# A change to a kernel

A Trainium2 kernel in Tile for eight cores. Each change is traced through the code before it is run; then its result is given, and at the end why.

## The inputs

From the reference program:

~~~python
D_MODEL = 2048
BATCH = 1
SEQ = 256
DEPTH = 1
D_MIX = D_MODEL
A_WIDTH = D_MIX // 2
A_HEADS = 8
A_HEAD_DIM = A_WIDTH // A_HEADS
IDX_HEADS = 16
IDX_DIM = 64
TOPK_MAX = 256
Q_BLOCK = 64
B_WIDTH = D_MIX - A_WIDTH
B_HEADS = 4
B_KEY_WIDTH = B_WIDTH // 2
B_DK = B_KEY_WIDTH // B_HEADS
B_DV = B_WIDTH // B_HEADS
GATE_RANK = 16
GATE_TEMP = 16.0
CHUNK = 64
NUM_BUCKETS = 32
MAX_DISTANCE = 128
EPS = 1e-6
IN_WIDTHS = (A_WIDTH, A_WIDTH, A_WIDTH, A_WIDTH,
             IDX_HEADS * IDX_DIM, IDX_DIM, IDX_HEADS,
             B_KEY_WIDTH, B_KEY_WIDTH, B_WIDTH, B_WIDTH,
             GATE_RANK)
IN_COLS = sum(IN_WIDTHS)
kernel_name = "hymba_dsa_gla_adaln_trunk"
_drawn_inputs = setup_float32
def setup_float32(seed: int = 0) -> dict:
    key = jax.random.key(0)
    ks = jax.random.split(key, 12)
    f32 = jnp.float32
    nrm = lambda k, shape, s: jax.random.normal(k, shape, f32) * s
    return {
        "x": nrm(ks[0], (BATCH, SEQ, D_MODEL), 1.0),
        "c": nrm(ks[1], (BATCH, D_MODEL), 1.0),
        "w_ada": nrm(ks[2], (DEPTH, D_MODEL, 3 * D_MODEL), 0.5 * D_MODEL ** -0.5),
        "b_ada": nrm(ks[3], (DEPTH, 3 * D_MODEL), 0.02),
        "norm_g": 1.0 + nrm(ks[4], (DEPTH, D_MODEL), 0.02),
        "w_in": nrm(ks[5], (DEPTH, D_MODEL, IN_COLS), D_MODEL ** -0.5),
        "w_alpha_up": nrm(ks[6], (DEPTH, GATE_RANK, B_KEY_WIDTH), GATE_RANK ** -0.5),
        "b_alpha": nrm(ks[7], (DEPTH, B_KEY_WIDTH), 0.02),
        "gla_g": 1.0 + nrm(ks[8], (DEPTH, B_DV), 0.02),
        "w_out": nrm(ks[9], (DEPTH, D_MIX, D_MODEL), D_MIX ** -0.5),
        "rel_bias": nrm(ks[10], (NUM_BUCKETS, A_HEADS), 0.5),
        "final_g": 1.0 + nrm(ks[11], (D_MODEL,), 0.02),
    }
def setup_float32(seed=0):
    import zlib
    import numpy as np
    out = dict(_drawn_inputs(seed))
    spreads = {}
    factors = {'b_ada': 3.811,
     'norm_g': 7.565,
     'b_alpha': 30.617,
     'gla_g': 33.376,
     'rel_bias': 3.618,
     'final_g': 8.644}
    for name, (base, spread) in spreads.items():
        noise = np.random.default_rng([zlib.crc32(name.encode()), seed]).standard_normal(out[name].shape)
        drawn = base * np.exp(spread * noise) if base else spread * noise
        out[name] = __import__('jax').numpy.asarray(drawn.astype(out[name].dtype))
    for name, factor in factors.items():
        out[name] = (out[name] * factor).astype(out[name].dtype)
    return out
def setup_inputs():
    return {k: jnp.asarray(v).astype(jnp.bfloat16) for k, v in setup_float32(0).items()}
~~~

## The kernel

This version passes the check below. Parts that the changes do not touch are left out, as marked.

~~~python
import math
import numpy as np
from concourse import bass, mybir
from concourse import libnrt as L
BF = mybir.dt.bfloat16
F32 = mybir.dt.float32
SYNC = mybir.DependencyInfo(mybir.DependencyClass.Sync, mybir.DependencyReason.DATA)
ACT = mybir.ActivationFunctionType
OP = mybir.AluOpType
AX = mybir.AxisListType
GROUPS = [list(range(8))]
EIGHT = ("core_a", "core_b", "hbm")
NEG = -(2.0 ** 100)
TAKEN = -(2.0 ** 127)
# ... lines 15 to 20 stand in the diff
        "w_out": (None, None, EIGHT),
        "rel_bias": (None, EIGHT),
        "final_g": (EIGHT,),
    }
def bucket_bounds():
    d = np.arange(256)
    df = np.maximum(d, 1).astype(np.float32)
    large = 16 + (np.log(df / np.float32(16)) / np.float32(math.log(8.0)) * np.float32(16)).astype(np.int32)
    large = np.minimum(large, 31)
    return np.where(d < 16, d, large)
def onehot_table():
    b = bucket_bounds()
    t = np.zeros((33, 384), np.float32)
    for j in range(383):
        d = 255 - j
        if d >= 0:
            t[b[d], j] = 1.0
        else:
            t[32, j] = 1.0
    return t
def selection_table():
    t = np.zeros((128, 32), np.float32)
    for p in range(128):
        t[p, p % 32] = 1.0
    return t
def head_table():
    t = np.zeros((16, 16), np.float32)
    for c in range(4):
        for e in range(2):
            for g in range(2):
                t[4 * (2 * g + c // 2) + 2 * (c % 2) + e, 4 * c + 2 * g + e] = 1.0
    return t
def causal_table():
    t = np.where(np.arange(256)[None, :] <= np.arange(256)[:, None], 0.0, NEG).astype(np.float32)
    return t.reshape(2, 8, 16, 256).transpose(1, 0, 2, 3).reshape(256, 256).astype(mybir.dt.np(BF))
def decay_table():
    tri = np.zeros((128, 128), np.float32)
    for c in (0, 64):
        tri[c:c + 64, c:c + 64] = -np.triu(np.ones((64, 64)))
    mid, last = tri[:, [31, 95]], tri[:, [63, 127]]
    return np.concatenate([tri - np.repeat(mid, 64, axis=1), last - mid, last, mid], axis=1)
def packed_table():
    t = np.zeros((8, 128, 183), np.float32)
    t[:, :, 0:32] = selection_table()
    t[:, :, 32:166] = decay_table()
    t[:, 0:16, 166:182] = head_table()
    t[0::2, :, 182] = 128.0 ** -0.5
    t[1::2, :, 182] = 1.0
    return t.reshape(1024, 183)
def peer(arm, r):
    phys = L.logical_to_physical_core_id(arm.logical - arm.logical % 8 + r, arm.node_id_4)
    pa = L.PhysicalAddress.from_phys(phys, node_id=arm.node_id_4)
    return dict(pid=pa.pnc, routing_id=pa.rid, dma_engine_mask=L.get_dma_mask_from_physical(arm.pa.phys, phys))
def arrivals(arm, r):
    phys = L.logical_to_physical_core_id(arm.logical - arm.logical % 8 + r, arm.node_id_4)
    return L.get_dma_mask_from_physical(phys, arm.pa.phys).bit_count()
def kernel(tc, ins, outs):
    nc = tc.nc
    with (
        tc.sbuf_pool(name="sb", bufs=1) as sb,
        tc.tile_pool(name="ps", bufs=8, space=bass.MemoryType.PSUM) as ps,
        tc.tile_pool(name="dr", bufs=1, space=bass.MemoryType.DRAM) as dr,
    ):
# ... lines 84 to 90 stand in the diff
    pair = pid // 2
    PE, DVE, ACTE, POOL, SP = (nc.tensor, nc.vector, nc.scalar, nc.gpsimd, nc.sync)
    onehot_d = nc.inline_tensor(onehot_table().astype(mybir.dt.np(BF)), name="onehot_tab")
    pack_d = nc.inline_tensor(packed_table(), name="pack_tab")
    causal_d = nc.inline_tensor(causal_table(), name="causal_tab")
    def bank(name):
        return ps.tile([128, 512], F32, name=name, tag="b")
    def bank16(name):
        return ps.tile([128, 1024], BF, name=name, tag="b")
# ... lines 100 to 112 stand in the diff
    vv = tile("vv", [128, 2, 2, 128], BF)
    gg = tile("gg", [128, 2, 256])
    msk = tile("msk", [32, 256], BF)
    mall = tile("mall", [128, 2, 256], BF)
    ssrow = tile("ssrow", [1, 256])
    ssall = tile("ssall", [2, 256])
    mixb = tile("mixb", [128, 256], BF)
    mixball = tile("mixball", [128, 8, 256], BF)
    mixa = tile("mixa", [128, 2, 128], BF)
# ... lines 122 to 134 stand in the diff
            for r in range(8):
                sent[r] += LINC
            return cc.remote_dma_broadcast_einops(dst, src, remote_sem=sem, local_sem=LOC, **pat)
        def exchange(sem, bufs, sends):
            for arm in tc.SwitchCoreId([E.Pool], n=128):
                me = arm.logical % 8
                n = 0
                for r, dst, src in sends(me):
                    to = peer(arm, r)
                    cc.remote_dma(dst, src, remote_sem=sem, local_sem=LOC, **to)
                    n += to["dma_engine_mask"].bit_count()
                if arm.logical < 8:
                    sent[me] += n
                total = sum(arrivals(arm, s) for s in range(8) for r, _, _ in sends(s) if r == me)
                if total:
                    cc.wait_inc(sem, total, acquire=bufs)
        flow = []
        def paced(inst, depth=3):
# ... lines 153 to 176 stand in the diff
        DVE.memset(ones32[:], 1.0)
        meanw = tile("meanw", [2, 128])
        DVE.memset(meanw[:], 1.0 / 256.0)
        eps = tile("eps", [128, 1])
# ... lines 181 to 322 stand in the diff
        def by_rank(a):
            return a.rearrange("p (t r q) -> p r t q", t=2, r=8)
        ACTE.copy(out=zst[:, :, 0], in_=by_rank(pz[0][:, 0:256]))
        gates["z"] = DVE.tensor_copy(out=zst[:, :, 1], in_=by_rank(pz[1][:, 0:256]))
        ACTE.copy(out=zbst[:, 0], in_=pz[0][:, 0:256])
        DVE.tensor_copy(out=zbst[:, 1], in_=pz[1][:, 0:256])
        def zq_sends(me):
            p, i = me // 2, me % 2
            return [(r, zq[:, p, :], zst[:, r].rearrange("p a b c -> p (a b c)")) for r in range(8)] if i == 0 else []
        def zb_sends(me):
            p, i = me // 2, me % 2
            return [(2 * (2 * (p % 2) + j) + e, zrx[:, p // 2], zbst[:, j])
# ... lines 335 to 364 stand in the diff
        for c in range(4):
            PE.matmul(piw[32 * c:32 * (c + 1), 0:4], lhsT=iwq[:].rearrange("h t q -> h (t q)"), rhs=hsel[:, 4 * c:4 * (c + 1)],
                      start=True, stop=True)
        iwp = tile("iwp", [128, 4])
        DVE.tensor_copy(out=iwp[:], in_=piw[:, 0:4])
        rl = tile("rl", [128, 4, 256])
        acc = tile("acc", [128, 256])
        psc = [bank(f"psc{i}") for i in range(4)]
        for g in range(2):
            for e in range(2):
                PE.matmul(psc[2 * g + e][:, 0:256], lhsT=zq[64 * e:64 * (e + 1), 2 * g:2 * g + 2, :].rearrange("p a b -> p (a b)"),
                          rhs=ikT[64 * e:64 * (e + 1), :], start=True, stop=True)
        DVE.tensor_scalar(acc[:], psc[0][:, 0:256], 0.0, iwp[:, 0:1], OP.max, OP.mult)
        for i in range(1, 4):
            ACTE.activation(rl[:, i, :], psc[i][:, 0:256], ACT.Relu)
            DVE.scalar_tensor_tensor(out=acc[:], in0=rl[:, i, :], scalar=iwp[:, i:i + 1], in1=acc[:], op0=OP.mult, op1=OP.add)
        v_proj(range(2, 4))
        ppre = bank("ppre")
        for t in range(2):
            s = slice(128 * t, 128 * (t + 1))
            PE.matmul(ppre[:, s], lhsT=baT[:, s], rhs=walpha[:], start=(t == 0), stop=False)
            PE.matmul(ppre[:, s], lhsT=ones[0:1, :], rhs=barow[:], start=False, stop=(t == 1))
        v_proj(range(4, 7))
        psel = bank("psel")
        PE.matmul(psel[0:32, 0:256], lhsT=sel, rhs=acc[:], start=True, stop=True)
        la = tile("la", [128, 256])
        lr = tile("lr", [128, 256])
        lm = tile("lm", [128, 256])
        ACTE.activation(la[:], ppre[:, 0:256], ACT.Abs)
        ACTE.activation(la[:], la[:], ACT.Exp, scale=-1.0)
        ACTE.activation(lr[:], ppre[:, 0:256], ACT.Relu, scale=-1.0)
        ACTE.activation(la[:], la[:], ACT.Ln, bias=1.0)
# ... lines 397 to 403 stand in the diff
        work = tile("work", [32, 256])
        top = tile("top", [32, 8, 8])
        DVE.tensor_tensor(work[:], psel[0:32, 0:256], causal[:], OP.add)
        for i in range(8):
            DVE.max(out=top[:, i, :], in_=work[:])
            DVE.match_replace(out=work[:], in_to_replace=top[:, i, :], in_values=work[:], imm_value=TAKEN)
        gates["m"] = DVE.tensor_scalar(msk[:], work[:], TAKEN, NEG, OP.not_equal, OP.mult)
        wo_v = ins["w_out"][0].rearrange("(k p) c -> p k c", p=128)
        for k in (8, 12, 0, 4):
            held = SP.dma_start(out=wo[:, k:k + 4, :], in_=wo_v[:, k:k + 4, :])
            if k == 8:
                after(held, "m")
            paced(held)
        v_proj(range(7, 13))
        pbc = bank("pbc")
        for t in range(2):
            PE.matmul(pbc[:, 134 * t:134 * (t + 1)], lhsT=lm[:, 128 * t:128 * (t + 1)], rhs=ntri, start=True, stop=True)
        v_proj(range(13, 16))
        bc = tile("bc", [128, 2, 134])
        ACTE.copy(out=bc[:], in_=pbc[:, 0:268].rearrange("p (a b) -> p a b", a=2))
        ACTE.copy(out=vst[:], in_=pv[:].rearrange("p (j t) -> p j t", j=2))
        def v_sends(me):
            p, i = me // 2, me % 2
            return [(2 * p + j, vv[:, i, t, :], vst[:, t, 128 * j:128 * (j + 1)]) for j in range(2) for t in range(2)]
        exchange(S_V, [vv[:]], v_sends)
        dd = tile("dd", [128, 2, 128])
        wlm = tile("wlm", [128, 3, 2, 2])
        POOL.tensor_scalar(dd[:], bc[:, :, 0:128], CLAMP, -CLAMP, OP.min, OP.max)
        ACTE.activation(wlm[:].rearrange("p w t c -> p t w c"), bc[:, :, 128:134].rearrange("p t (w c) -> p t w c", w=3), ACT.Exp, scale=1.0 / 16)
        wl = wlm[:].rearrange("p w t c -> p w (t c)")
        ddf = dd[:].rearrange("p a b -> p (a b)")
        eq = tile("eq", [128, 256])
        ek = tile("ek", [128, 256])
        ACTE.activation(ek[:], ddf, ACT.Exp, scale=-1.0 / 16)
        ACTE.activation(eq[:], ddf, ACT.Exp, scale=1.0 / 16, bias=qbias[:, 0:1])
        qt = tile("qt", [128, 256], BF)
        kt = tile("kt", [128, 256], BF)
        POOL.tensor_tensor(kt[:], ek[:], zrx[:, 1], OP.mult)
        POOL.tensor_tensor(qt[:], eq[:], zrx[:, 0], OP.mult)
        px = [bank("px0"), bank("px1")]
        columns(lambda j: (px[j][:, 0:256], True, True), wx, (0, 1), range(16))
        for j in range(2):
            ACTE.activation(xst[:, j, :], px[j][:, 0:256], ACT.Copy, scale=xscale)
        def x_sends(me):
            p, i = me // 2, me % 2
            return [(2 * p + j, qk[:, i, :], xst[:, j, :]) for j in range(2)]
        exchange(S_X, [qk[:]], x_sends)
        pkt = bank16("pkt")
        for t in range(2):
            PE.transpose(pkt[:, 128 * t:128 * (t + 1)], kt[:, 128 * t:128 * (t + 1)], ident[:])
        pat = bank("pat")
        for t in range(2):
            s = slice(128 * t, 128 * (t + 1))
            PE.matmul(pat[:, s], lhsT=kt[:, s], rhs=qt[:, s], start=True, stop=True)
        ktT = tile("ktT", [128, 2, 128], BF)
        atf = tile("atf", [128, 2, 128], BF)
        ACTE.copy(out=ktT[:], in_=pkt[:, 0:256].rearrange("p (a b) -> p a b", a=2))
        ACTE.copy(out=atf[:], in_=pat[:, 0:256].rearrange("p (a b) -> p a b", a=2))
        atm = tile("atm", [128, 2, 128], BF)
        for t in range(2):
            POOL.affine_select(out=atm[:, t, :], in_=atf[:, t, :], pattern=[[1, 128]], compare_op=OP.is_ge, fill=0.0,
                               base=0, channel_multiplier=-1)
        POOL.memset(atm[0:64, :, 64:128], 0.0)
        inc = sum(bcast(mall[:, t, :], msk[16 * t:16 * (t + 1), :], S_M, repeat="R q s -> S (R q) s") for t in range(2))
        cc.wait_inc(S_M, inc, acquire=[mall[:]])
        py = [bank("py0"), bank("py1")]
        sge = tile("sge", [128, 2, 256])
        def silu(j):
            ACTE.activation(sge[:, j, :], py[j][:, 0:256], ACT.Exp, scale=-1.0)
            ACTE.activation(sge[:, j, :], sge[:, j, :], ACT.Ln, bias=1.0)
            ACTE.activation(sge[:, j, :], sge[:, j, :], ACT.Exp, scale=-1.0)
            DVE.tensor_tensor(gg[:, j, :], py[j][:, 0:256], sge[:, j, :], OP.mult)
        y_of = lambda j: (py[j][:, 0:256], True, True)
        columns(y_of, wy, (1,), range(0, 4))
        pu = [bank("pu0"), bank("pu1")]
        uw = tile("uw", [128, 3, 128])
        for j in range(3):
            lo = 64 * (j % 2)
            o = 64 * (j - j % 2)
            PE.matmul(pu[j % 2][:, o:o + 128], lhsT=ktT[lo:lo + 64, j // 2, :], rhs=vv[lo:lo + 64, 1, j // 2, :],
                      start=True, stop=True)
            ACTE.activation(uw[:, j, :], pu[j % 2][:, o:o + 128], ACT.Copy, scale=wl[:, 0, j:j + 1])
        stm = tile("stm", [128, 3, 128], BF)
        for j in range(1, 3):
            DVE.scalar_tensor_tensor(out=uw[:, j, :], in0=uw[:, j - 1, :], scalar=wl[:, 1, j:j + 1],
                                     in1=uw[:, j, :], op0=OP.mult, op1=OP.add)
        DVE.tensor_tensor(stm[:], uw[:], wl[:, 2, 1:4].unsqueeze(2).to_broadcast([128, 3, 128]), OP.mult)
        columns(y_of, wy, (1,), range(4, 16))
        silu(1)
        columns(y_of, wy, (0,), range(0, 4))
        po = bank("po")
        for t in range(2):
            s = slice(128 * t, 128 * (t + 1))
            PE.matmul(po[:, s], lhsT=vv[:, 1, t, :], rhs=atm[:, t, :], start=(t == 0), stop=False)
        for j in (1, 2, 3):
            s = slice(64 * j, 64 * (j + 1))
            PE.matmul(po[:, s], lhsT=stm[:, j - 1, :], rhs=qt[:, s], start=False, stop=(j == 3))
# ... lines 501 to 503 left out
        ACTE.copy(out=gcf[:], in_=glag[:])
        ACTE.activation(osq[:], po[:, 0:256], ACT.Square)
        columns(y_of, wy, (0,), range(4, 8))
        pss = bank("pss")
        PE.matmul(pss[0:1, 0:256], lhsT=ones[:, 0:1], rhs=osq[:], start=True, stop=True)
        ACTE.copy(out=ssrow[:], in_=pss[0:1, 0:256])
        ACTE.activation(osb[:], po[:, 0:256], ACT.Copy, scale=gcf[:, 0:1])
        def s_sends(me):
            p, i = me // 2, me % 2
            return [(2 * p + j, ssall[i:i + 1, :], ssrow[:]) for j in range(2)]
        exchange(S_SS, [ssall[:]], s_sends)
        nmx = tile("nmx", [128, 2])
        sm = tile("sm", [128, 2])
        pr = tile("pr", [128, 384], BF)
        dg = tile("dg", [128, 2, 128], BF)
        pT = tile("pT", [128, 384], BF)
        lsl = [slice(0, 128), slice(128, 384)]
        plg = [bank("plg0"), bank("plg1")]
        for t in range(2):
            n = 128 * (t + 1)
            PE.matmul(plg[t][:, 0:n], lhsT=ident[:], rhs=tb[:, 256 - n:256], start=True, stop=False)
            PE.matmul(plg[t][:, 0:n], lhsT=qk[:, 0, 128 * t:128 * (t + 1)], rhs=qk[:, 1, 0:n], start=False, stop=False)
            PE.matmul(plg[t][:, 0:n], lhsT=ident[:], rhs=mall[:, t, 0:n], start=False, stop=True)
        for t in range(2):
            n = 128 * (t + 1)
            DVE.tensor_reduce(nmx[:, t:t + 1], plg[t][:, 0:n], AX.X, OP.max, negate=True)
            ACTE.activation(pr[:, lsl[t]], plg[t][:, 0:n], ACT.Exp, bias=nmx[:, t:t + 1], accum_out=sm[:, t:t + 1])
        columns(y_of, wy, (0,), range(8, 16))
        silu(0)
        pgt = bank("pgt")
        for k in range(16):
            for h in range(2):
                PE.matmul(pgt[:, h:h + 1], lhsT=wg[:, k, 128 * h:128 * (h + 1)], rhs=cT[:, k:k + 1],
                          start=(k == 0 and h == 0), stop=False)
        for h in range(2):
            PE.matmul(pgt[:, h:h + 1], lhsT=brow[0:1, 2, 128 * h:128 * (h + 1)], rhs=ones[0:1, 0:1],
                      start=False, stop=(h == 1))
        pms = bank("pms")
        PE.matmul(pms[:, 0:256], lhsT=meanw[:], rhs=ssall[:], start=True, stop=True)
        rr = tile("rr", [128, 256])
        ACTE.activation(rr[:], pms[:, 0:256], ACT.Ln, bias=eps[:, 0:1])
        ACTE.activation(rr[:], rr[:], ACT.Exp, scale=-0.5)
        og = tile("og", [128, 256])
        DVE.tensor_tensor(og[:], osb[:], gg[:, 1, :], OP.mult)
        gtc = tile("gtc", [128, 2])
        gdg = tile("gdg", [128, 2, 128], BF)
        ACTE.copy(out=gtc[:], in_=pgt[:, 0:2])
        for t in range(2):
            DVE.reciprocal(sm[:, t:t + 1], sm[:, t:t + 1])
            DVE.tensor_scalar(dg[:, t, :], ident[:], sm[:, t:t + 1], None, OP.mult)
        for h in range(2):
            DVE.tensor_scalar(gdg[:, h, :], ident[:], gtc[:, h:h + 1], None, OP.mult)
        DVE.tensor_tensor(mixb[:], og[:], rr[:], OP.mult)
        cc.wait_inc(S_MB, bcast(mixball[:], mixb[:], S_MB, repeat="R p f -> S p R f"), acquire=[mixball[:]])
        ppt = [bank("ppt0"), bank("ppt1")]
        poa = [bank("poa0"), bank("poa1")]
        for t in range(2):
            n = 128 * (t + 1)
            for b in range(t + 1):
                PE.matmul(ppt[t][:, 128 * b:128 * (b + 1)], lhsT=pr[:, 128 * (t + b):128 * (t + b + 1)], rhs=dg[:, t, :],
                          start=(b == 0), stop=(b == t))
            ACTE.copy(out=pT[:, lsl[t]], in_=ppt[t][:, 0:n])
        pg = bank("pg")
        PE.matmul(pg[:, 0:256], lhsT=ones[:], rhs=gdg[:].rearrange("p a b -> p (a b)"), start=True, stop=False)
        PE.matmul(pg[:, 256:512], lhsT=ones[0:1, :], rhs=fgrow[:], start=False, stop=True)
        gbc = tile("gbc", [128, 256], BF)
        fgb = tile("fgb", [128, 256])
        wog = tile("wog", [128, 16, 256], BF)
        ACTE.copy(out=gbc[:], in_=pg[:, 0:256])
        ACTE.copy(out=fgb[:], in_=pg[:, 256:512])
        def gate(k):
            DVE.tensor_tensor(wog[:, k:k + 4, :], wo[:, k:k + 4, :], gbc[:].unsqueeze(1).to_broadcast([128, 4, 256]), OP.mult)
        for t in range(2):
            for b in range(t + 1):
                PE.matmul(poa[t][:, 0:128], lhsT=vv[:, 0, b, :], rhs=pT[:, 128 * (t + b):128 * (t + b + 1)],
                          start=(b == 0), stop=(b == t))
            DVE.tensor_tensor(mixa[:, t, :], poa[t][:, 0:128], gg[:, 0, 128 * t:128 * (t + 1)], OP.mult)
            sem = (S_MA0, S_MA1)[t]
            cc.wait_inc(sem, bcast(mixaall[t][:], mixa[:, t, :], sem, repeat="R p f -> S p R f"), acquire=[mixaall[t][:]])
        for k in (8, 12, 0, 4):
# ... lines 584 to 590 stand in the diff
        wo_b(0)
        wo_b(1)
        zsq = tile("zsq", [128, 256], BF)
        fs = tile("fs", [128, 2])
        res = tile("res", [128, 2, 2048], BF)
        out_v = out[0].rearrange("(t p) d -> p t d", p=128)
        for t in range(2):
            for r in range(8):
                PE.matmul(pyo[t][:, 0:256], lhsT=mixaall[t][:, r, :], rhs=wog[:, r, :], start=False, stop=(r == 7))
            ACTE.activation(zsq[:], pyo[t][:, 0:256], ACT.Square, accum_out=zssall[t][:, 0:1])
            def q_sends(me):
                return [(0, zssall[t][:, me:me + 1], zssall[t][:, 0:1])] if me else []
            def o_sends(me):
                return [(0, zall[t][:, me], zall[t][:, 0])] if me else []
            exchange((S_Q0, S_Q1)[t], [zssall[t][:]], q_sends)
            DVE.tensor_tensor(zall[t][:, 0, :], pyo[t][:, 0:256], fgb[:], OP.mult)
            exchange((S_O0, S_O1)[t], [zall[t][:]], o_sends)
        for t in range(2):
            DVE.tensor_reduce(fs[:, t:t + 1], zssall[t][:], AX.X, OP.add)
            ACTE.activation(fs[:, t:t + 1], fs[:, t:t + 1], ACT.Ln, scale=1.0 / 2048, bias=eps[:, 0:1])
            ACTE.activation(fs[:, t:t + 1], fs[:, t:t + 1], ACT.Exp, scale=-0.5)
            r_v = res[:, t, :].rearrange("p (r c) -> p r c", r=8)
            DVE.tensor_scalar(r_v[:, 0:6], zall[t][:, 0:6], fs[:, t:t + 1], None, OP.mult)
            ACTE.activation(r_v[:, 6:8], zall[t][:, 6:8], ACT.Copy, scale=fs[:, t:t + 1])
            SP.dma_start(out=out_v[:, t, :], in_=res[:, t, :])
        for arm in tc.SwitchCoreId([E.Pool], n=128):
            cc.wait_inc(LOC, sent[arm.logical % 8], block_collective=True)
~~~

## The check

Each version is built for the chip and then run in the instruction-level simulator with its race detector on. The run must end, and the outputs must be finite and agree with the reference within bounds. A version can fail by a data race, a semaphore race, a deadlock, NaN or inf, wrong values, a read of memory that it has not written, or a refusal by the build. The simulator fills memory that was never written with NaN and refuses most reads of bytes that still belong to an earlier tile. Tile gives a tile its slot at its first write; tiles of one tag take their slots in the order in which the code first writes them, while other ready work may be reordered; a deadlock over slots is found when the kernel is built.

## Change 1, to the kernel above

~~~diff
--- before.py
+++ after.py
@@ -15,6 +15,8 @@
 CLAMP = 16.0 * 80.0
 def input_shard_spec():
     return {
+        "x": (None, None, EIGHT),
+        "norm_g": (None, EIGHT),
         "w_alpha_up": (None, None, ("core_a", "core_b")),
         "b_alpha": (None, ("core_a", "core_b")),
         "gla_g": (None, "hbm"),
@@ -84,7 +86,6 @@
         body(tc, nc, ins, outs[0], sb, ps, dr)
 def body(tc, nc, ins, out, sb, ps, dr):
     pid = nc.sync.partition_id()
-    pid_pe = nc.tensor.partition_id()
     pid_act = nc.scalar.partition_id()
     pid_ve = nc.vector.partition_id()
     par = pid % 2
@@ -100,13 +101,16 @@
     def tile(name, shape, dt=F32):
         return sb.tile(shape, dt, name=name)
     modc = tile("modc", [128, 4])
-    modall = tile("modall", [128, 8, 4])
+    hown = tile("hown", [128, 2, 256], BF)
+    hT = [tile(f"hT{b}", [128, 8, 256], BF) for b in range(2)]
+    ssx = tile("ssx", [128, 2])
+    ssxall = tile("ssxall", [128, 8, 2])
     zst = tile("zst", [128, 8, 2, 2, 16])
     zq = tile("zq", [128, 4, 64])
     zbst = tile("zbst", [128, 2, 256])
     zrx = tile("zrx", [128, 2, 256])
-    wsl = tile("wsl", [128, 2, 112], BF)
-    ws = tile("ws", [128, 8, 224], BF)
+    wsl = tile("wsl", [128, 2, 96], BF)
+    ws = tile("ws", [128, 8, 192], BF)
     xst = tile("xst", [128, 2, 256])
     qk = tile("qk", [128, 2, 256])
     vst = tile("vst", [128, 2, 256], BF)
@@ -122,13 +126,13 @@
     mixaall = [tile(f"mixaall{t}", [128, 8, 128], BF) for t in range(2)]
     zall = [tile(f"zall{t}", [128, 8, 256], BF) for t in range(2)]
     zssall = [tile(f"zssall{t}", [128, 8]) for t in range(2)]
-    shared = [t[:] for t in (modall, ws, zq, zrx, qk, vv, mall, ssall, mixball, *mixaall, *zall, *zssall)]
+    shared = [t[:] for t in (ssxall, *hT, ws, zq, zrx, qk, vv, mall, ssall, mixball, *mixaall, *zall, *zssall)]
     E = mybir.EngineType
     with (
         tc.manual_schedule(engines={E.PE, E.DVE, E.Activation, E.Pool, E.SP}),
-        tc.collective(replica_groups=GROUPS, shared_outs=shared, sems=16) as cc,
+        tc.collective(replica_groups=GROUPS, shared_outs=shared, sems=18) as cc,
     ):
-        (S_WS, S_MOD, S_Z, S_ZB, S_X, S_V, S_M, S_SS, S_MB, S_MA0, S_MA1, S_O0, S_O1, S_Q0, S_Q1, LOC) = cc.sems
+        (S_XS, S_H0, S_H1, S_WS, S_Z, S_ZB, S_X, S_V, S_M, S_SS, S_MB, S_MA0, S_MA1, S_O0, S_O1, S_Q0, S_Q1, LOC) = cc.sems
         sent = {r: 0 for r in range(8)}
         LINC = POOL.remote_dma_broadcast_local_sem_inc
         def bcast(dst, src, sem, **pat):
@@ -153,24 +157,29 @@
             if len(flow) >= depth:
                 tc.add_manual_dep(inst.ins, flow[-depth], SYNC, reason="bounded number of loads in flight")
             flow.append(inst.ins.name)
-        x_sb = tile("x_sb", [128, 2, 2048], BF)
-        x_v = ins["x"][0].rearrange("(t p) d -> p t d", p=128)
-        ACTE.dma_start(out=x_sb[:, 0, :], in_=x_v[:, 0, :])
-        ACTE.dma_start(out=x_sb[:, 1, :], in_=x_v[:, 1, :])
+        x_sb = tile("x_sb", [128, 2, 256], BF)
+        crow = tile("crow", [16, 128], BF)
         brow = tile("brow", [1, 3, 256], BF)
         gcol = tile("gcol", [128, 2], BF)
         onehot = tile("onehot", [33, 384], BF)
         relb = tile("relb", [32, 1], BF)
+        ACTE.dma_start(out=crow[:], in_=ins["c"][0].rearrange("(k p) -> k p", p=128))
+        ACTE.dma_start(out=x_sb[:], in_=ins["x"][0].rearrange("(t p) d -> p t d", p=128))
         ACTE.preload_act_table_set("natural_log_exp_and_others")
-        crow = tile("crow", [16, 128], BF)
-        SP.dma_start(out=crow[:], in_=ins["c"][0].rearrange("(k p) -> k p", p=128))
         w_ada = ins["w_ada"][0].rearrange("(k p) c -> p k c", p=128)
         w_in = ins["w_in"][0].rearrange("(k p) c -> p k c", p=128)
+        w_in_b = ins["w_in"][0].rearrange("(r b p) c -> p b r c", b=2, p=128)
         wss = tile("wss", [128, 16, 2, 256], BF)
         for kk in range(0, 16, 4):
             for j in range(2):
                 paced(SP.dma_start(out=wss[:, kk:kk + 4, j, :],
                                    in_=w_ada[:, kk:kk + 4, bass.ds(pid * 256 + 2048 * j, 256)]), 5)
+            if kk == 0:
+                SP.dma_start(out=brow[:], in_=ins["b_ada"].rearrange("o (j c) -> o j c", j=3)[:, :, bass.ds(pid * 256, 256)])
+            if kk == 4:
+                SP.dma_start(out=gcol[:], in_=ins["norm_g"][0].rearrange("(k p) -> p k", p=128))
+        SP.dma_start(out=wsl[:, :, 0:80], in_=w_in[:, bass.ds(pid * 2, 2), 5120:5200])
+        SP.dma_start(out=wsl[:, :, 80:96], in_=w_in[:, bass.ds(pid * 2, 2), 8272:8288])
         ones = tile("ones", [128, 128], BF)
         DVE.memset(ones[:], 1.0)
         ones32 = tile("ones32", [128, 128])
@@ -181,142 +190,114 @@
         DVE.memset(eps[:], 1e-6)
         qbias = tile("qbias", [128, 1])
         DVE.memset(qbias[:], -0.5 * math.log(128.0))
-        DVE.memset(wsl[:, :, 80:96], 0.0)
         ident = tile("ident", [128, 128], BF)
         POOL.affine_select(out=ident[:], in_=ones[:], pattern=[[-1, 128]], compare_op=OP.is_equal, fill=0.0,
                            base=0, channel_multiplier=1)
         relw = tile("relw", [33, 128], BF)
         POOL.memset(relw[:], NEG)
+        walpha = tile("walpha", [32, 128], BF)
+        POOL.memset(walpha[:], 0.0)
+        ident32 = tile("ident32", [128, 128])
+        DVE.tensor_copy(out=ident32[:], in_=ident[:])
+        sq = tile("sq", [128, 2, 256], BF)
+        for t in range(2):
+            ACTE.activation(sq[:, t, :], x_sb[:, t, :], ACT.Square, accum_out=ssx[:, t:t + 1])
+        cc.wait_inc(S_XS, bcast(ssxall[:], ssx[:], S_XS, repeat="R p f -> S p R f"), acquire=[ssxall[:]])
         for t in range(2):
             POOL.memset(zssall[t][:], 0.0)
             POOL.memset(zall[t][:], 0.0)
-        ident32 = tile("ident32", [128, 128])
-        DVE.tensor_copy(out=ident32[:], in_=ident[:])
         wz, wx, wv, wy, wg, wo = (tile(n, [128, 16, 256], BF) for n in ("wz", "wx", "wv", "wy", "wg", "wo"))
-        def load(dst, src, off, ks=(0, 4, 8, 12)):
+        def load(dst, off, ks=(0, 4, 8, 12)):
             for k in ks:
-                paced(SP.dma_start(out=dst[:, k:k + 4, :], in_=src[:, k:k + 4, bass.ds(off, 256)]))
+                paced(SP.dma_start(out=dst[:, k:k + 4, :], in_=w_in_b[:, k // 8, k % 8:k % 8 + 4, bass.ds(off, 256)]))
         wz_off = pair * 256 + par * 1104 + 4096
-        SP.dma_start(out=wsl[:, :, 0:80], in_=w_in[:, bass.ds(pid * 2, 2), 5120:5200])
-        SP.dma_start(out=wsl[:, :, 96:112], in_=w_in[:, bass.ds(pid * 2, 2), 8272:8288])
-        load(wz, w_in, wz_off, (0, 4))
+        load(wz, wz_off, (0, 4))
         csig = tile("csig", [16, 128])
         ACTE.activation(csig[:], crow[:], ACT.Exp, scale=-1.0)
-        ACTE.dma_start(out=brow[:], in_=ins["b_ada"].rearrange("o (j c) -> o j c", j=3)[:, :, bass.ds(pid_act * 256, 256)])
-        ACTE.dma_start(out=gcol[:], in_=ins["norm_g"][0].rearrange("(k p) -> p k", p=128)[:, bass.ds(pid_act * 2, 2)])
-        ACTE.dma_start(out=relb[:], in_=ins["rel_bias"][:, :])
         DVE.tensor_scalar(csig[:], csig[:], 1.0, None, OP.add)
         DVE.reciprocal(csig[:], csig[:])
         cact_r = tile("cact_r", [16, 128], BF)
         DVE.tensor_tensor(cact_r[:], csig[:], crow[:], OP.mult)
-        sq = tile("sq", [128, 2048], BF)
-        ssx = tile("ssx", [128, 2])
+        pxt = bank16("pxt")
+        for t in range(2):
+            for b in range(2):
+                PE.transpose(pxt[:, 256 * b + 128 * t:256 * b + 128 * (t + 1)], x_sb[:, t, 128 * b:128 * (b + 1)], ident[:])
+        pcg = bank16("pcg")
+        PE.transpose(pcg[:, 0:16], cact_r[:], ident[0:16, 0:16])
+        cT = tile("cT", [128, 16], BF)
+        DVE.tensor_copy(out=cT[:], in_=pcg[:, 0:16])
         rsx = tile("rsx", [128, 2])
         rdg = tile("rdg", [128, 2, 128])
-        rbc = tile("rbc", [128, 2, 128])
-        uT = tile("uT", [128, 16, 256])
-        cT = tile("cT", [128, 16], BF)
-        pts = {}
-        prb = [None, None]
-        def transposes(t):
-            for h in range(2):
-                pt = pts[t, h] = bank16(f"pxt{t}{h}")
-                for k in range(8):
-                    kk = 8 * h + k
-                    PE.transpose(pt[:, 128 * k:128 * (k + 1)], x_sb[:, t, 128 * kk:128 * (kk + 1)], ident[:])
-        def rstd(t):
-            ACTE.activation(sq[:], x_sb[:, t, :], ACT.Square, accum_out=ssx[:, t:t + 1])
-            ACTE.activation(rsx[:, t:t + 1], ssx[:, t:t + 1], ACT.Ln, scale=1.0 / 2048, bias=eps[:, 0:1])
-            ACTE.activation(rsx[:, t:t + 1], rsx[:, t:t + 1], ACT.Exp, scale=-0.5)
-        def spread(t):
+        rbc = tile("rbc", [128, 256])
+        uT = tile("uT", [128, 2, 256])
+        DVE.tensor_reduce(rsx[:], ssxall[:].rearrange("p r t -> p t r"), AX.X, OP.add)
+        ACTE.activation(rsx[:], rsx[:], ACT.Ln, scale=1.0 / 2048, bias=eps[:, 0:1])
+        ACTE.activation(rsx[:], rsx[:], ACT.Exp, scale=-0.5)
+        for t in range(2):
             DVE.tensor_scalar(rdg[:, t, :], ident32[:], rsx[:, t:t + 1], None, OP.mult)
-            prb[t] = bank(f"prb{t}")
-            PE.matmul(prb[t][:, 0:128], lhsT=ones32[:], rhs=rdg[:, t, :], start=True, stop=True)
-        def spread_copy(t):
-            DVE.tensor_copy(out=rbc[:, t, :], in_=prb[t][:, 0:128])
-        def scaled(t, h):
-            DVE.tensor_tensor(uT[:, 8 * h:8 * h + 8, 128 * t:128 * (t + 1)],
-                              pts[t, h][:].rearrange("p (k c) -> p k c", k=8),
-                              rbc[:, t, :].unsqueeze(1).to_broadcast([128, 8, 128]), OP.mult)
-        transposes(0)
-        rstd(0)
-        rstd(1)
+        prb = bank("prb")
+        PE.matmul(prb[:, 0:256], lhsT=ones32[:], rhs=rdg[:].rearrange("p a b -> p (a b)"), start=True, stop=True)
+        DVE.tensor_copy(out=rbc[:], in_=prb[:, 0:256])
+        DVE.tensor_tensor(uT[:], pxt[:, 0:512].rearrange("p (b c) -> p b c", b=2),
+                          rbc[:].unsqueeze(1).to_broadcast([128, 2, 256]), OP.mult)
+        ACTE.dma_start(out=relb[:], in_=ins["rel_bias"][:, :])
         pack = tile("pack", [128, 183])
         causal = tile("causal", [32, 256], BF)
         barow = tile("barow", [1, 128], BF)
         glag = tile("glag", [128, 1], BF)
-        walpha = tile("walpha", [16, 128], BF)
         fgrow = tile("fgrow", [1, 256], BF)
         ACTE.dma_start(out=onehot[:], in_=onehot_d[:, :])
         ACTE.dma_start(out=pack[:], in_=pack_d[bass.ds(pid_act * 128, 128), :])
         ACTE.dma_start(out=causal[:], in_=causal_d[bass.ds(pid_act * 32, 32), :])
         ACTE.dma_start(out=barow[:], in_=ins["b_alpha"][:, :])
         ACTE.dma_start(out=glag[:], in_=ins["gla_g"].rearrange("o p -> p o"))
-        ACTE.dma_start(out=walpha[:], in_=ins["w_alpha_up"][0])
+        ACTE.dma_start(out=walpha[16:32, :], in_=ins["w_alpha_up"][0])
         ACTE.dma_start(out=fgrow[:], in_=ins["final_g"].rearrange("(o p) -> o p", o=1))
+        POOL.tensor_copy(out=relw[0:32, :], in_=relb[:].to_broadcast([32, 128]))
         sel, ntri, hsel, xscale = pack[:, 0:32], pack[:, 32:166], pack[0:16, 166:182], pack[:, 182:183]
-        pcg = bank16("pcg")
-        PE.transpose(pcg[:, 0:16], cact_r[:], ident[0:16, 0:16])
-        DVE.tensor_copy(out=cT[:], in_=pcg[:, 0:16])
-        spread(0)
-        transposes(1)
-        spread_copy(0)
-        scaled(0, 0)
-        spread(1)
-        scaled(0, 1)
-        spread_copy(1)
-        scaled(1, 0)
-        scaled(1, 1)
-        POOL.tensor_copy(out=relw[0:32, :], in_=relb[:].to_broadcast([32, 128]))
         pmod = bank("pmod")
-        warm = bank("warm")
         for k in range(16):
             for j in range(2):
                 for h in range(2):
                     c = 2 * j + h
                     PE.matmul(pmod[:, c:c + 1], lhsT=wss[:, k, j, 128 * h:128 * (h + 1)], rhs=cT[:, k:k + 1],
                               start=(k == 0 and c == 0), stop=(k == 15 and c == 3))
-            if k == 0:
+            if k == 3:
                 for j in range(2):
                     for h in range(2):
                         PE.matmul(pmod[:, 2 * j + h:2 * j + h + 1], lhsT=brow[0:1, j, 128 * h:128 * (h + 1)],
                                   rhs=ones[0:1, 0:1], start=False, stop=False)
-            if k in (11, 15):
-                for w in range(2):
-                    PE.matmul(warm[:], lhsT=wss[:, k, 0, 0:128], rhs=wss[:, k - w].rearrange("p a b -> p (a b)"),
-                              start=True, stop=True)
         DVE.scalar_tensor_tensor(out=modc[:, 0:2], in0=pmod[:, 2:4], scalar=1.0, in1=gcol[:], op0=OP.add, op1=OP.mult)
         made = DVE.tensor_copy(out=modc[:, 2:4], in_=pmod[:, 0:2])
-        cc.wait_inc(S_MOD, bcast(modall[:], modc[:], S_MOD, repeat="R p f -> S p R f"), acquire=[modall[:]])
+        gates = {"h": made}
+        def after(inst, gate):
+            tc.add_manual_dep(inst.ins, gates[gate].ins.name, SYNC, reason="leave the queues to the exchange")
+        DVE.tensor_scalar(hown[:, 0, :], uT[:, 0, :], modc[:, 0:1], modc[:, 2:3], OP.mult, OP.add)
+        ACTE.activation(hown[:, 1, :], uT[:, 1, :], ACT.Identity, bias=modc[:, 3:4], scale=modc[:, 1:2])
+        for b in range(2):
+            sem = (S_H0, S_H1)[b]
+            cc.wait_inc(sem, bcast(hT[b][:], hown[:, b, :], sem, repeat="R p f -> S p R f"), acquire=[hT[b][:]])
+        cc.wait_inc(S_WS, bcast(ws[:], wsl[:].rearrange("p a c -> p (a c)"), S_WS, repeat="R p f -> S p R f"), acquire=[ws[:]])
+        warm = bank("warm")
+        for w in range(6):
+            PE.matmul(warm[:], lhsT=wss[:, w, 0, 0:128], rhs=wss[:, w].rearrange("p a b -> p (a b)"), start=True, stop=True)
         pb = bank("pb")
         PE.matmul(pb[:, 0:384], lhsT=relw[:], rhs=onehot[:], start=True, stop=True)
         brep = tile("brep", [128, 384], BF)
-        gates = {"mod": made}
-        def after(inst, gate):
-            tc.add_manual_dep(inst.ins, gates[gate].ins.name, SYNC, reason="leave the queues to the exchange")
-        held = SP.dma_start(out=wz[:, 8:12, :], in_=w_in[:, 8:12, bass.ds(wz_off, 256)])
-        after(held, "mod")
+        bd = dr.tile([128, 384], BF, name="bd")
+        wv_off = pair * 256 + par * 4176 + 2048
+        held = SP.dma_start(out=wz[:, 8:12, :], in_=w_in_b[:, 1, 0:4, bass.ds(wz_off, 256)])
+        after(held, "h")
         paced(held)
-        load(wz, w_in, wz_off, (12,))
-        wv_off = pair * 256 + par * 4176 + 2048
-        load(wv, w_in, wv_off)
-        bd = dr.tile([128, 384], BF, name="bd")
-        hT = tile("hT", [128, 16, 256], BF)
-        for k in range(16):
-            a1 = modall[:, k // 2, k % 2:k % 2 + 1]
-            b1 = modall[:, k // 2, 2 + k % 2:3 + k % 2]
-            if k in (1, 6, 10, 13):
-                POOL.tensor_scalar(hT[:, k, :], uT[:, k, :], a1, b1, OP.mult, OP.add)
-            elif k in (2, 5, 8, 12, 15):
-                ACTE.activation(hT[:, k, :], uT[:, k, :], ACT.Identity, bias=b1, scale=a1)
-            else:
-                DVE.tensor_scalar(hT[:, k, :], uT[:, k, :], a1, b1, OP.mult, OP.add)
-        cc.wait_inc(S_WS, bcast(ws[:], wsl[:].rearrange("p a c -> p (a c)"), S_WS, repeat="R p f -> S p R f"), acquire=[ws[:]])
+        load(wz, wz_off, (12,))
+        load(wv, wv_off, (0, 4))
+        def h(k):
+            return hT[k // 8][:, k % 8, :]
         def columns(ps_of, w, js, ks):
             for k in ks:
                 for j in js:
                     p, first, last = ps_of(j)
-                    PE.matmul(p, lhsT=w[:, k, 128 * j:128 * (j + 1)], rhs=hT[:, k, :],
+                    PE.matmul(p, lhsT=w[:, k, 128 * j:128 * (j + 1)], rhs=h(k),
                               start=(k == 0 and first), stop=(k == 15 and last))
         pz = [bank("pz0"), bank("pz1")]
         columns(lambda j: (pz[j][:, 0:256], True, True), wz, (0, 1), range(16))
@@ -335,30 +316,31 @@
                     for j in range(2) for e in range(2)] if i == 1 else []
         exchange(S_Z, [zq[:]], zq_sends)
         exchange(S_ZB, [zrx[:]], zb_sends)
-        wx_off = pair * 256 + par * 1024
-        held = SP.dma_start(out=wx[:, 0:4, :], in_=w_in[:, 0:4, bass.ds(wx_off, 256)])
+        held = SP.dma_start(out=wv[:, 8:12, :], in_=w_in_b[:, 1, 0:4, bass.ds(wv_off, 256)])
         after(held, "z")
         paced(held)
-        load(wx, w_in, wx_off, (4, 8, 12))
+        load(wv, wv_off, (12,))
+        load(wx, pair * 256 + par * 1024)
         for off, j in ((7248, 1), (3072, 0)):
             for k in (0, 8):
-                paced(SP.dma_start(out=wy[:, k:k + 8, 128 * j:128 * (j + 1)], in_=w_in[:, k:k + 8, bass.ds(pid * 128 + off, 128)]))
+                paced(SP.dma_start(out=wy[:, k:k + 8, 128 * j:128 * (j + 1)],
+                                   in_=w_in_b[:, k // 8, :, bass.ds(pid * 128 + off, 128)]))
         psm = bank("psm")
         for k in range(16):
-            PE.matmul(psm[0:112, 0:256], lhsT=ws[:, k // 2, 112 * (k % 2):112 * (k % 2 + 1)], rhs=hT[:, k, :],
+            PE.matmul(psm[0:96, 0:256], lhsT=ws[:, k % 8, 96 * (k // 8):96 * (k // 8 + 1)], rhs=h(k),
                       start=(k == 0), stop=(k == 15))
         ikT = tile("ikT", [128, 256])
         iwq = tile("iwq", [16, 2, 16])
-        baT = tile("baT", [16, 256], BF)
+        baT = tile("baT", [32, 256], BF)
         DVE.tensor_copy(out=iwq[:].unsqueeze(2), in_=psm[64:80, 0:256].rearrange("h (t r q) -> h t r q", t=2, r=8)[:, :, bass.ds(pid_ve, 1), :])
         for e in range(2):
             ACTE.copy(out=ikT[64 * e:64 * (e + 1), :], in_=psm[0:64, 0:256])
-        ACTE.copy(out=baT[:], in_=psm[96:112, 0:256])
+        ACTE.copy(out=baT[:], in_=psm[64:96, 0:256])
         pv = bank("pv")
         def v_proj(ks):
             for k in ks:
                 for t in range(2):
-                    PE.matmul(pv[:, 256 * t:256 * (t + 1)], lhsT=hT[:, k, 128 * t:128 * (t + 1)], rhs=wv[:, k, :],
+                    PE.matmul(pv[:, 256 * t:256 * (t + 1)], lhsT=h(k)[:, 128 * t:128 * (t + 1)], rhs=wv[:, k, :],
                               start=(k == 0 and t == 0), stop=(k == 15 and t == 1))
         v_proj(range(0, 2))
         piw = bank("piw")
@@ -397,7 +379,8 @@
         POOL.tensor_tensor(lm[:], la[:], lr[:], OP.add)
         ACTE.copy(out=brep[:], in_=pb[:, 0:384])
         SP.dma_start(out=bd[:], in_=brep[:])
-        load(wg, w_ada, pid * 256 + 4096)
+        for k in range(0, 16, 4):
+            paced(SP.dma_start(out=wg[:, k:k + 4, :], in_=w_ada[:, k:k + 4, bass.ds(pid * 256 + 4096, 256)]))
         tb = tile("tb", [128, 256], BF)
         skew = bd[:].rearrange("p j -> (p j)")[127:127 + 383 * 128].rearrange("(p j) -> p j", j=383)
         SP.dma_start(out=tb[:], in_=skew[:, 0:256])
@@ -584,7 +567,7 @@
             gate(k)
         pyo = [bank("pyo0"), bank("pyo1")]
         def wo_b(t):
-            PE.matmul(pyo[t][:, 0:256], lhsT=ident[:], rhs=x_sb[:, t, bass.ds(pid_pe * 256, 256)], start=True, stop=False)
+            PE.matmul(pyo[t][:, 0:256], lhsT=ident[:], rhs=x_sb[:, t, :], start=True, stop=False)
             for r in range(8):
                 PE.matmul(pyo[t][:, 0:256], lhsT=mixball[:, r, 128 * t:128 * (t + 1)], rhs=wog[:, 8 + r, :],
                           start=False, stop=False)
~~~

### Trace

1. Hunks, in order.
- Shard spec: `x` and `norm_g` become split over eight cores.
- `pid_pe` goes.
- Tiles: `modall` out; `hown`, `hT[0..1]`, `ssx`, `ssxall` in; `wsl`, `ws` narrow from 112 to 96 columns per block.
- `shared` and sems: 16 become 18; S_MOD out, S_XS, S_H0, S_H1 in.
- Loads: `x_sb` is [128,2,256], `crow` moves to ACTE, `brow` and `gcol` to SP, and `w_in_b` is a new view.
- Preparation: `walpha` has 32 rows; sums of squares are exchanged; each core forms only its two blocks of h and broadcasts them; `warm` now has six matmuls after the broadcasts.
- Projections: `h(k)` replaces `hT[:, k, :]`; `psm` has 96 rows and `baT` 32; `wv`/`wx` loads are reordered.
- Tail: `wg` is loaded inline, and the residual reads `x_sb[:, t, :]`.

2. Does the shard of `x` belong to the core that modulates it? `w_alpha_up` is split by (core_a, core_b) and `gla_g` by hbm, which fits pair and parity, so EIGHT gives 2·pair + par = pid. Existing uses agree: `w_out` columns and `final_g` are split by EIGHT, and core 0 collects core me's columns in `zall[t][:, me]`. `x` local is 256 columns starting at 256·pid. `wss` takes `pid * 256 + 2048 * j`, and `brow` takes `pid * 256` with the SP register on SP. `gcol` from a 256-long local vector gives [128,2]. All name the same channels.

3. Sum of squares. `ssx[:, t]` is the sum over the core's 256 columns. The broadcast puts core r's pair in `ssxall[:, r, :]`, and `"p r t -> p t r"` reduced on X gives 2048-column sums in [128,2]. `scale=1.0 / 2048` fits. Writers of `ssx` are the two ACT accumulations, both before `bcast` in program order and tracked by tile. Nothing writes `ssx` again, so the outgoing DMA source is stable.

4. Transpose layout. The write `pxt[:, 256 * b + 128 * t:...]` from `x_sb[:, t, 128*b:...]`: for (b,t) = (0,0) columns 0–127, (0,1) 128–255, (1,0) 256–383, (1,1) 384–511. The read `pxt[:, 0:512]` as (b c), c=256, gives block b with tokens t·128+q. `prb` is ones32ᵀ·rdg, so column 128t+q holds rsx[q,t]; `rbc` broadcasts over b. The output of 256 fp32 fits a bank. The one PSUM input of the DVE product is `pxt`; `rbc` is in SBUF, which keeps the Trainium skill's limit of one PSUM tensor input per Vector instruction.

5. Modulation. `pmod` columns 0,1 are shift and 2,3 scale. `modc[:, 0:2]` = (scale+1)·g, `modc[:, 2:4]` = shift. Block 0 uses columns 0 and 2, block 1 uses 1 and 3. The sole `start=True` is k=0, c=0; the other columns then find clear bits and overwrite, and the bias matmuls at k=3 add to columns already written. `brow` is issued on SP after the first two `wss` loads, before any gate, so k=3 does not wait on something behind it.

6. Block order of K. `hT[b][:, r]` is global block 2r+b. `h(k)` gives b=k//8, r=k%8: k=0 is block 0, k=5 block 10, k=8 block 1, k=15 block 15. The view `"(r b p) c -> p b r c"` has row 256r+128b+p, the same block. `load` for k=12 reads `w_in_b[:, 1, 4:8]`, blocks 9, 11, 13, 15, into `dst[:, 12:16]`: matched. `held` for `wz` and `wv` reads `[:, 1, 0:4]` into 8:12: matched. `wy` for k=8 reads all r with b=1: matched. `ws[:, k % 8, 96 * (k // 8):...]` holds core r's `wsl[:, b]`, loaded from block 2·pid+b: matched. `wg` pairs with `cT[:, k]` in natural order and uses `w_ada` unpermuted: matched.

7. Narrow columns. The input widths sum to 5120 for the index key, 5184 index weights, ending at 5200; the gate occupies 8272–8287. `wsl` 0:80 and 80:96 are both fully loaded, so the removed zero fill leaves no unwritten byte. `psm` rows 64–79 are index weights and 80–95 the gate. `baT` copies 64–95 into rows 0–31, starting at a quadrant boundary. `walpha` rows 0–15 are zeroed and 16–31 loaded; rows 0–15 of `baT` are finite, so they add zero. The DMA into `walpha[16:32, :]` follows the POOL memset of the whole tile, an overlap that tile orders.

8. Is the name `h` safe? `for h in range(2)` occurs in the `pmod` loop, before `def h(k)`, and again in the `pgt` loops, where it rebinds `h` to an integer. The last user is `columns(y_of, wy, (0,), range(8, 16))`, which stands before `pgt`. After it come `gate`, `wo_b` and the exchanges, none calling `h`. Between the definition and that call the loop names are c, g, e, t, i, j, k. Lines 501–503 are left out; `gcf`, `osq` and `osb` must be made there. The rebinding comes too late to hurt.

9. PSUM slots, first-write order: pxt, pcg, prb, pmod, warm, pb, pz0, pz1 fill eight. psm needs one: pxt's last reader is the `uT` product, far earlier. Between them psm, pv, piw, psc0 and psc1 take the slots of pxt, pcg, prb, pmod and warm (no reader). pb stays until the `brep` copy, behind the ACT reads of psc on the same queue. Would psc2 need pb's slot? By then pz0 and pz1 are freed by their copies, and slots come from a free pool; live tiles are pb, pv, piw and psc0–3, seven. ppre can be the eighth, and psel takes a slot once piw or psc0 is read. No cycle appears.

10. Engine queues. ACT waits for the rsx reduction, which needs POOL's S_XS wait; POOL before that has only `ident`, `relw` and `walpha`, needing DVE's `ones`. POOL then waits for `relb`, issued by ACT after the rsx Exp: no return edge. SP's gate "h" needs `made`, which needs `wss`, `brow` and `gcol`, all issued earlier on SP, and `crow` on ACT. Gate "z" needs `wz`, complete before it. The second half of `wv` first feeds `v_proj(range(7, 13))`, after psel, while of the gates it depends only on "z". The gate named "mod" has no remaining user; neither has `pid_pe`.

11. Semaphores. The tuple has 18 names, `sems=18`. Each of S_XS, S_H0, S_H1 and S_WS has one broadcast and one wait on every core in the same POOL order, so each wait has its own increments. `bcast` still adds LINC to `sent` for the final LOC wait.

12. `zssall`/`zall` memsets now follow the S_XS wait. Could a peer write core 0's `zall` first? A peer sends only after S_MA0 data from core 0, which depends on later POOL work (`lm`, `kt`) waited on by other engines, and on core 0's h broadcast. The memsets lie earlier on POOL's queue, which the Trainium skill calls strict FIFO per Q7 core, and a waited completion there covers all eight cores' earlier shares. The order holds.

13. Residual: `x_sb[:, t, :]` is the core's own 256 columns, the same range as the old dynamic slice. `x_sb` is not rewritten.

14. Nothing found breaks. The fp32 sums over K run in a new order, a rounding-level change that could only touch near-tied top-k choices. The riskiest new access is reading remote `hT` through `h(k)` with permuted weights; it is closed by `acquire=[hT[b][:]]` and the `(r b p)` view. The forecast is a pass, with residual doubt over the ready signals of the new shared buffers.

Verdict before the run: it passes the check (chance of passing: 84 in 100).

### Result

The version passed the check.

## Why change 1 passed

A near version read memory that it had not written, or went out of bounds:

~~~text
concourse.bass_interp.WorkerFailure: Worker process crashed during simulation: 1 (exit code 1), 3 (exit code 1), 8 (exit code 1)
Worker 1 raised RuntimeError: Attempt to read data for sbuf tensor relb_148 (id: 41) accessed memory that's uninitialized
(The other workers' errors are in this exception's `raised`, and on stderr.)
~~~

From that version to this one:

~~~diff
--- before.py
+++ after.py
@@ -241,5 +241,4 @@
         DVE.tensor_tensor(uT[:], pxt[:, 0:512].rearrange("p (b c) -> p b c", b=2),
                           rbc[:].unsqueeze(1).to_broadcast([128, 2, 256]), OP.mult)
-        POOL.tensor_copy(out=relw[0:32, :], in_=relb[:].to_broadcast([32, 128]))
         ACTE.dma_start(out=relb[:], in_=ins["rel_bias"][:, :])
         pack = tile("pack", [128, 183])
@@ -255,4 +254,5 @@
         ACTE.dma_start(out=walpha[16:32, :], in_=ins["w_alpha_up"][0])
         ACTE.dma_start(out=fgrow[:], in_=ins["final_g"].rearrange("(o p) -> o p", o=1))
+        POOL.tensor_copy(out=relw[0:32, :], in_=relb[:].to_broadcast([32, 128]))
         sel, ntri, hsel, xscale = pack[:, 0:32], pack[:, 32:166], pack[0:16, 166:182], pack[:, 182:183]
         pmod = bank("pmod")
~~~

The version holds because each new buffer is written, in program order, before its reader. The tightest place is `relb`. The change moves its load on the ACT queue to after the `uT` product, as `ACTE.dma_start(out=relb[:], in_=ins["rel_bias"][:, :])`, and puts `POOL.tensor_copy(out=relw[0:32, :], in_=relb[:].to_broadcast([32, 128]))` after the `fgrow` load. Tile derives the wait from the order in which the code writes accesses, so the copy waits for the load.

In the near version the same copy stands one line above that load. No earlier write exists for the read to depend on, and the simulator reports `Attempt to read data for sbuf tensor relb_148`, "uninitialized". The two differ only in that line's place, so the message pins the cause.

The exchanges hold by their acquire lists: reads of `hT[b]`, `ssxall` and `ws` wait for the announced counts, although `cc.wait_inc` itself holds no engine. The K permutation is consistent: `"(r b p) c -> p b r c"` puts block 2r+b where `hT[k // 8][:, k % 8, :]` has it, and `ws[:, k % 8, 96 * (k // 8):...]` follows the same map.

The trace in hindsight. The forecast was right. Step 10 has POOL wait for `relb` and looks there only for a cycle; the trace never checked that the code writes the load before the copy into `relw`, on which that wait rests.

Step 10 is false in "POOL's S_XS wait"; its "POOL then waits for `relb`" is true, since the copy into `relw` runs on POOL and waits for that load. A default `cc.wait_inc` executes nothing on Pool; the `ssxall` readers wait, here the DVE reduction. Step 12 is false in "memsets now follow the S_XS wait": they follow the send, not a wait for S_XS. Step 11's "each wait has its own increments" stands.

Step 9 relied on a free-pool guess for slots, and step 8 left lines 501–503 open. Step 8's list of loop names also leaves out `off`, which does no harm. The build settles the doubt on a deadlock over slots; the run settles those on near-tied top-k choices and ready signals in the simulator only, and nothing about the chip.

To carry over. When a change moves a load to a later place or another queue, check for each moved buffer that the code writes the load before its first reader, since Tile orders a read only after writes that stand earlier.
